# A change to a kernel

A Trainium2 kernel in raw Bass. Each change is traced through the code before it is run; then its result is given, and at the end why.

## The inputs

From the reference program:

~~~python
D_MODEL = 1024
BATCH = 1
SEQ = 1024
DEPTH = 1
DEC_BATCH = 8
DEC_SEQ = 4
PAST_LEN = 1024
PAGE_SIZE = 128
PLE_DIM = 256
GROUP_W = D_MODEL // 4
CONV_W = 3
POOL_WINDOWS = (2, 4, 8, 16)
POOL_GW = GROUP_W // len(POOL_WINDOWS)
POOL_BUF = max(POOL_WINDOWS) - 1
DSA_HEADS = 4
DSA_HD = GROUP_W // DSA_HEADS
IDX_HEADS = 8
IDX_HD = 64
IDX_SCALE = IDX_HEADS ** -0.5 * IDX_HD ** -0.5
TOPK_MAX = 256
DIFF_HEADS = 4
DIFF_VD = GROUP_W // DIFF_HEADS
DIFF_QD = DIFF_VD // 2
D_FF = 2816
Q_BLOCK = 128
EPS = 1e-6
SPLIT_SIZES = (GROUP_W, GROUP_W, GROUP_W,
               GROUP_W,
               DSA_HEADS * DSA_HD, DSA_HD, DSA_HD,
               IDX_HEADS * IDX_HD, IDX_HEADS, IDX_HD,
               DIFF_HEADS * 2 * DIFF_QD, DIFF_HEADS * 2 * DIFF_QD, DIFF_HEADS * DIFF_VD)
D_IN = sum(SPLIT_SIZES)
kernel_name = 'hymba_style_hybrid_decode_step'
~~~

The reference program's inputs, by name, type and shape:

~~~text
x_prompt: float32 [1, 1024, 1024]
x_sample: float32 [8, 4, 1024]
state_conv_a: float32 [1, 8, 2, 256]
state_pool: float32 [1, 8, 15, 256]
state_ffn: float32 [1, 8, 2, 2816]
cache_c_k: float32 [80, 1, 128, 64]
cache_c_v: float32 [80, 1, 128, 64]
cache_c_idx: float32 [80, 1, 128, 64]
cache_d_k: float32 [80, 1, 128, 4, 64]
cache_d_v: float32 [80, 1, 128, 4, 64]
page_table: int32 [8, 8]
p_prompt: float32 [1, 1, 1024, 256]
p_sample: float32 [1, 8, 4, 256]
norm_mix: float32 [1, 1024]
w_in: float32 [1, 1024, 2760]
conv_a: float32 [1, 3, 256]
pool_maps: float32 [1, 4, 64, 64]
pool_scale: float32 [1, 256]
diff_lambda: float32 [1, 4, 32]
diff_subln: float32 [1, 64]
w_out: float32 [1, 1024, 1024]
norm_ffn: float32 [1, 1024]
w_gate: float32 [1, 1024, 2816]
w_up: float32 [1, 1024, 2816]
conv_ffn: float32 [1, 3, 2816]
w_down: float32 [1, 2816, 1024]
norm_ple: float32 [1, 1024]
w_ple_gate: float32 [1, 1024, 1024]
w_ple: float32 [1, 256, 1024]
norm_final: float32 [1024]
~~~

## The kernel

This version passes the check below. Parts that the changes do not touch are left out, as marked.

~~~python
import math
from contextlib import ExitStack
import numpy as np
import concourse.bass as bass
from concourse import mybir
P = 128
D = 1024
KC = D // P
SEQ, DB, DT = 1024, 8, 4
NS = DB * DT
NT = SEQ + NS
TC = NT // 3
QT = SEQ // P
PAST, PAGE = 1024, 128
NPG = PAST // PAGE
NK = PAST + NS
# ... lines 17 to 20 left out
HD = 64
# ... lines 22 to 29 left out
KA, KB, QI, CQ, DK, DQ, CV, DV = 8, 9, 10, 14, 16, 18, 20, 21
# ... lines 31 to 37 left out
TILES = list(range(TOPK // P, QT))
SC_AT = {i: sum((j + 1) * P for j in TILES if j < i) for i in TILES}
SC_S = sum((j + 1) * P for j in TILES)
SC_N = SC_S + NK
NTOP = len(TILES) + 1
# ... lines 43 to 48 left out
    at, out = 0, {}
# ... lines 50 to 59 left out
def build(nc, d):
# ... lines 61 to 63 left out
    with ExitStack() as ctx:
        def sb(name, shape, dt=f32):
            return ctx.enter_context(nc.sbuf_tensor(name, shape, dt))
        def sem(name):
            return ctx.enter_context(nc.semaphore(name))
        arena_at = (nc.sbuf_base + 31) // 32 * 32
        arena = sb("arena", [P, 2 * KC * NT])
        xh = nc.alloc_sbuf_tensor_at("xh", [P, KC, NT], f32r, offset=arena_at)
        xl = nc.alloc_sbuf_tensor_at("xl", [P, KC, NT], f32r, offset=arena_at + 4 * KC * NT)
        taken = [0]
        def carve(n):
            taken[0] += n
            assert taken[0] <= 2 * KC * NT
            return arena[:, taken[0] - n:taken[0]]
        vtok = carve((QT + 1) * 384).rearrange("p (t f) -> p t f", f=384)
        SC = carve(SC_N)
        YF = carve(SC_N)
# ... lines 81 to 87 stand in the diff
        mx = carve(4)
        nm = carve(4)
        sm = carve(4)
        cf = carve(4)
# ... lines 92 to 98 left out
        Z = sb("Z", [P, NZ, NT])
# ... lines 100 to 102 left out
        pages = sb("pages", [P, 3 * 2 * KC * P])
# ... lines 104 to 108 left out
        ones = sb("ones", [P, P])
        ptab = sb("ptab", [1, DB * NPG], i32)
        TN = sb("TN", [P, 3, NT])
        small = sb("small", [P, 40])
        ps = [ctx.enter_context(nc.psum_tensor(f"ps{j}", [P, 4, 512], f32)) for j in range(2)]
        def c_(name, rows=P):
            at, n = CONST[name]
            return cst[0:rows, at:at + n]
# ... lines 117 to 119 left out
        class Chain:
            def __init__(self, eng, name):
                self.eng, self.sem, self.n = eng, sem(name), 0
# ... lines 123 to 138 left out
        w_lo = sem("w_lo_split")
        w_used = sem("w_used")
# ... lines 141 to 144 left out
        def split_lo(dve, n, slot):
            dve.wait_ge(w_hi, n + 1)
            nc.vector.tensor_tensor(wl[:, slot], wr[:, slot], wh[:, slot].bitcast(f32), ALU.subtract).then_inc(w_lo, 1)
        def three_pass(out, w_at, x_at, start, stop):
            for t, (w, x) in enumerate(((wh, xh), (wl, xh), (wh, xl))):
                last = nc.tensor.matmul(out, w_at(w), x_at(x), start=start and t == 0, stop=stop and t == 2)
            return last
        def bank(j):
            return ps[j // 4][:, j % 4]
        class Norm:
            def __init__(self, name, src, gain, split=True):
                self.src, self.gain, self.split = src, p_(gain), split
                self.sq, self.sum, self.stat = sem(name + "_squares"), sem(name + "_sums"), sem(name + "_stat")
                self.std, self.diag, self.bcast = sem(name + "_std"), sem(name + "_diag"), sem(name + "_bcast")
                self.xn, self.hi, self.lo = sem(name + "_scaled"), sem(name + "_hi"), sem(name + "_lo")
                self.rec = sem(name + "_rec")
            def act(self, act, ready):
                for k in range(KC):
# ... lines 163 to 166 left out
                    nc.scalar.activation(dst, self.src(k), ACT.Square).then_inc(self.sq, 1)
                act.wait_ge(self.stat, 1)
                nc.scalar.activation(small[:, 0:QT], bank(0)[:, 0:QT], ACT.Identity, bias=eps[:, :], scale=1.0 / D)
                nc.scalar.activation(small[0:NS, QT:QT + 1], bank(0)[0:NS, QT:QT + 1], ACT.Identity, bias=eps[0:NS, :],
                                     scale=1.0 / D).then_inc(self.std, 1)
                if self.split:
                    for k in range(KC):
                        act.wait_ge(self.xn, k + 1)
                        nc.scalar.activation(xh[:, k], TN[:, 1 + k % 2], ACT.Copy).then_inc(self.hi, 1)
            def dve(self, dve):
                for k in range(1, KC):
# ... lines 178 to 180 left out
                    nc.vector.tensor_tensor(TN[:, 0], TN[:, 0], TN[:, 1 + k % 2], ALU.add).then_inc(self.sum, 1)
                dve.wait_ge(self.rec, 1)
                for t in range(QT):
                    nc.vector.tensor_scalar(TN[:, 0, t * P:(t + 1) * P], c_("ident"), small[:, 10 + t:11 + t], None, ALU.mult)
                nc.vector.tensor_scalar(diag_s[:, :], c_("ident", NS)[:, 0:NS], small[0:NS, 10 + QT:11 + QT], None,
                                        ALU.mult).then_inc(self.diag, 1)
                dve.wait_ge(self.bcast, 1)
                for k in range(KC):
                    if k >= 2:
                        self.wait_row(dve, k)
                    nc.vector.scalar_tensor_tensor(TN[:, 1 + k % 2], self.src(k), self.gain[:, k:k + 1], rstd_bc,
                                                   ALU.mult, ALU.mult).then_inc(self.xn, 1)
                    if self.split:
                        dve.wait_ge(self.hi, k + 1)
                        nc.vector.tensor_tensor(xl[:, k], TN[:, 1 + k % 2], xh[:, k].bitcast(f32),
                                                ALU.subtract).then_inc(self.lo, 1)
            def pool(self, pool):
                pool.wait_ge(self.std, 1)
                nc.gpsimd.tensor_tensor(small[:, 10:10 + QT], small[:, 0:QT], neghalf[:, 0:QT], ALU.pow)
                nc.gpsimd.tensor_tensor(small[0:NS, 10 + QT:11 + QT], small[0:NS, QT:QT + 1], neghalf[0:NS, 0:1],
                                        ALU.pow).then_inc(self.rec, 1)
            def wait_row(self, dve, k):
                if self.split:
                    dve.wait_ge(self.lo, k - 1)
            def pe(self, pe):
                pe.wait_ge(self.sum, KC - 1)
                for t in range(QT + 1):
                    w = P if t < QT else NS
                    last = nc.tensor.matmul(bank(0)[0:w, t:t + 1], TN[:, 0, t * P:t * P + w], ones[:, 0:1],
                                            start=True, stop=True)
                last.then_inc(self.stat, 1)
                pe.wait_ge(self.diag, 1)
                for t in range(QT + 1):
                    w = P if t < QT else NS
                    rhs = TN[:, 0, t * P:(t + 1) * P] if t < QT else diag_s[:, :]
                    last = nc.tensor.matmul(rstd_bc[:, t * P:t * P + w], ones[0:w, :], rhs, start=True, stop=True)
                last.then_inc(self.bcast, 1)
        rstd_bc = ps[1][:, :, :].rearrange("p a b -> p (a b)")[:, 0:NT]
        diag_s = sb("diag_s", [NS, NS])
        eps = sb("eps", [P, 1])
        neghalf = sb("neghalf", [P, QT])
        norm_mix = Norm("norm_mix", lambda k: Z[:, k], "g_mix")
        def project_pe(pe, n, slot, first):
            pe.wait_ge(w_lo, n + 1)
            if not first:
                pe.wait_ge(evac, n - 1)
            for c in range(3):
                for k in range(KC):
                    last = three_pass(ps[slot][:, c, 0:TC], lambda w: w[:, slot, k], lambda x: x[:, k, c * TC:(c + 1) * TC],
                                      k == 0, k == KC - 1)
            last.then_inc(w_used, 1)
        relu = TN[:, 0:2]
        CM = TN[:, 2, 0:SEQ]
        Pb = Z[:, QI:QI + 4].rearrange("p (a b) t -> p a b t", a=2)
        PT = Z[:, CV:CV + 2]
# ... lines 236 to 254 left out
        ITEMS = []
# ... lines 256 to 260 left out
        NI = len(ITEMS)
        PROMPT = ("diff", "dsa")
        FIRST_DSA = ITEMS.index(("dsa", 1, 0))
        def maps_of(n):
            return 1 if ITEMS[n][0] == "dsa" else 2
        def unit(n, m=0):
            return sum(maps_of(a) for a in range(n)) + m
        def tile_no(n):
            return sum(ITEMS[a][0] in PROMPT for a in range(n)) // 4
        def sample_no(n):
            return sum(ITEMS[a][0] not in PROMPT for a in range(n))
        def ends_tile(n):
            return ITEMS[n][0] in PROMPT and ITEMS[n][2] == 3
        qk_mm = sem("logits_product")
        row_max = sem("logits_masked")
        neg_max = sem("negated_maxima")
        exp_done = sem("exponentials")
        combined = sem("maps_combined")
        p_tr = sem("probs_transposed")
        p_cp = sem("probs_copied")
        pv_mm = sem("values_product")
        so_cp = sem("sample_output")
        ss_ready = sem("head_squares")
        head_rstd = sem("head_rstd")
# ... lines 285 to 290 stand in the diff
            for t in range(QT + 1):
                w = P if t < QT else NS
# ... lines 293 to 295 left out
                    last = nc.tensor.transpose(bank(6 + t % 2)[0:w, j * P:(j + 1) * P], Z[:, CV + j, t * P:t * P + w], c_("ident"))
                last.then_inc(v_tr, 1)
        PER_SAMPLE = len(IDX) // DB
        def pe_idx(pe):
            for u, (i, h) in enumerate(IDX):
                if u >= 2:
                    pe.wait_ge(idx_relu, u - 1)
                half = slice(HD * (h % 2), HD * (h % 2) + HD)
                keys = KA if h % 2 else KB
                S = (i + 1) * P
# ... lines 306 to 319 left out
        def pe_logits(pe, n):
            kind, i, h = ITEMS[n]
            for m in range(maps_of(n)):
# ... lines 323 to 326 left out
                if kind in PROMPT:
                    S = (i + 1) * P
# ... lines 329 to 333 left out
                    for a in range(0, S, 512):
                        w = min(512, S - a)
                        last = nc.tensor.matmul(out[:, a:a + w], Z[part, q, i * P:(i + 1) * P], Z[part, k, a:a + w],
# ... lines 337 to 346 stand in the diff
                    if m == 0:
                        pe.wait_ge(c_in[i % 2], 16 * 2 * NPG * (i // 2 + 1))
                    for half in range(1 if m else 2):
                        w = NS if m else 512
                        at = PAST * m + 512 * half
                        dst = out[0:32, half * 512:half * 512 + w]
                        for b in range(2):
                            keys = ka_new[0:HD, :] if m else dsa_pages(i, b)[0:HD, 4 * half:4 * half + 4, 0:P]
# ... lines 355 to 358 left out
        def pe_outputs(pe, n):
            kind, i, h = ITEMS[n]
            pe.wait_ge(p_cp, n + 1)
            pt = PT[:, n % 2]
            if kind in PROMPT:
                if h == 0 and tile_no(n) >= 2:
                    pe.wait_ge(o_cp, tile_no(n) - 1)
                v = P + HD * h if kind == "diff" else 0
                for b in range(i + 1):
                    last = nc.tensor.matmul(bank(6 + tile_no(n) % 2)[:, h * HD:(h + 1) * HD], pt[:, b * P:(b + 1) * P],
                                            vtok[:, b, v:v + HD], start=b == 0, stop=b == i)
            else:
                if (kind, i) == ("sdsa", 0):
                    pe.wait_ge(dmean, 1)
                for c in range(2):
# ... lines 374 to 380 stand in the diff
                            out, p = bank(5)[0:HD, c * 16:c * 16 + 16], pt[0:rows, g * 32 + c * 16:g * 32 + c * 16 + 16]
                        last = nc.tensor.matmul(out, v, p, start=g == 0, stop=g == NPG)
            last.then_inc(pv_mm, 1)
        def pe_transposes(pe, n):
            kind, i, h = ITEMS[n]
            pe.wait_ge(combined, n + 1)
            if n >= 1:
                pe.wait_ge(p_cp, n)
            if n >= 1 and ITEMS[n - 1][0] not in PROMPT:
                pe.wait_ge(so_cp, sample_no(n))
# ... lines 391 to 411 stand in the diff
                last.then_inc(o_tr, 1)
        def act_values(act):
            for t in range(QT + 1):
                w = P if t < QT else NS
                act.wait_ge(v_tr, t + 1)
                nc.scalar.activation(vtok[0:w, t], bank(6 + t % 2)[0:w, 0:384], ACT.Copy).then_inc(v_cp, 1)
        def act_idx(act):
            for u, (i, h) in enumerate(IDX):
                S = (i + 1) * P
# ... lines 421 to 423 left out
                nc.scalar.activation(relu[:, u % 2, 0:S], flat(u % 2)[:, 0:S], ACT.Relu, scale=IDX_SCALE).then_inc(idx_relu, 1)
                if u % (4 * PER_SAMPLE) == 4 * PER_SAMPLE - 1:
                    act_sidx(act, u // (4 * PER_SAMPLE))
        def act_lambda(act):
            act.wait_ge(lam_sum, 1)
            nc.scalar.activation(lamw[:, 2:4], lamw[:, 0:2], ACT.Exp).then_inc(lam_exp, 1)
        def act_maps(act):
            for c in range(2):
                act.wait_ge(maps_mm, c + 1)
                for a in range(3):
                    last = nc.scalar.activation(Z[:, GC + c, a * TC:(a + 1) * TC], bank(3 * c + a)[:, 0:TC], ACT.Copy,
                                                scale=p_("pool_scale")[:, c:c + 1])
# ... lines 436 to 444 stand in the diff
                    o = bank(5)[0:HD, 0:32].rearrange("p (b h t) -> p h b t", b=2, h=4)
                    for h in range(4):
# ... lines 447 to 468 stand in the diff
                        last = nc.scalar.activation(pt[:, b * P:b * P + w], bank(4 + b // 4)[:, 0:w], ACT.Copy)
                else:
                    nc.scalar.activation(pt[:, 0:NPG * 32], bank(4)[:, 0:NPG * 32], ACT.Copy)
                    last = nc.scalar.activation(pt[0:NS, NPG * 32:NPG * 32 + 32], bank(4)[0:NS, NPG * 32:NPG * 32 + 32], ACT.Copy)
# ... lines 473 to 481 stand in the diff
                    dst = Z[:, (PV if kind == "diff" else GH) + j, i * P:(i + 1) * P]
                    last = nc.scalar.activation(dst, src, ACT.Copy, scale=subln[:, :] if kind == "diff" else 1.0)
                last.then_inc(o_cp, 1)
        subln = sb("subln", [P, 1])
        def dve_idx(dve, link):
            for u, (i, h) in enumerate(IDX):
                at, S = SC_AT[i], (i + 1) * P
# ... lines 489 to 492 left out
                nc.vector.scalar_tensor_tensor(SC[:, at:at + S], relu[:, u % 2, 0:S], vtok[:, i, HD + h:HD + h + 1], before,
                                               ALU.mult, ALU.add).then_inc(idx_acc, 1)
# ... lines 495 to 498 left out
        def dve_conv(dve, link, c):
            n = 2 + SEQ + DB * 6
            U, T = scratch[:, 0:n], scratch[:, n:2 * n]
# ... lines 502 to 563 left out
        CNT, POS, SGN, KK, THI, CAND, GE, TLO, NEED, TMAG, THR, RANK, NBIAS = range(13)
        def col(a, j=None, rows=P):
            return tk[0:rows, a] if j is None else tk[0:rows, a, j:j + 1]
        def count(j, src, scalar, op, out):
            at, S, rows = scores(j)
# ... lines 569 to 574 left out
        def top_sign(dve, link, j, part):
            at, S, rows = scores(j)
# ... lines 577 to 593 left out
        signed = sem("magnitudes_set")
# ... lines 595 to 613 left out
        def top_take(dve, n):
            src, T, b = bit_of(n)
            return nc.vector.scalar_tensor_tensor(col(T), col(GE), float(2 ** b), col(T), ALU.mult, ALU.add)
        def top_candidate(dve, n):
            src, T, b = bit_of(n)
# ... lines 619 to 621 left out
        def top_counts(dve, n):
            src, T, b = bit_of(n)
            for t, j in enumerate(DVE_TOP):
                at, S, rows = scores(j)
# ... lines 626 to 629 left out
        def act_counts(act, n):
            src, T, b = bit_of(n)
            act.wait_ge(cand_set, bits_before(n) + 1)
            for t, j in enumerate(ACT_TOP):
                at, S, rows = scores(j)
# ... lines 635 to 637 left out
                nc.scalar.activation(act_junk[:, 0:S], src[:, at:at + S], ACT.Sign, bias=col(NBIAS, j),
                                     accum_out=col(CNT, j)).then_inc(act_counted, 1)
        def top_ties(dve, link, n):
            tiles = range(4) if n == TIES[0] else range(4, NTOP)
            for j in tiles:
                at, S, rows = scores(j)
# ... lines 644 to 656 left out
        def top_mask(dve, link, j):
            at, S, rows = scores(j)
# ... lines 659 to 666 left out
        def top_step(dve, link, n):
            if n == 0:
# ... lines 669 to 671 left out
                dve.wait_ge(signed, NTOP)
# ... lines 673 to 676 left out
                if n == min(MASKS):
                    top_thresholds(dve, link)
                top_mask(dve, link, MASKS[n])
# ... lines 680 to 687 stand in the diff
                src, top = flat(u % 2), mx[:, c + m:c + m + 1]
# ... lines 689 to 703 stand in the diff
            k = maps_of(n)
            if kind not in PROMPT:
# ... lines 706 to 708 left out
            nc.vector.tensor_scalar(nm[0:rows, c:c + k], mx[0:rows, c:c + k], -SCALE[kind], None, ALU.mult).then_inc(neg_max, 1)
        def sum_col(n):
            return 4 * (tile_no(n) % 2) + ITEMS[n][2]
        def dve_item(dve, chain, n):
# ... lines 713 to 716 left out
            S, c = (i + 1) * P, 2 * ((n - 1) % 2)
            if kind:
                dve.wait_ge(exp_done, n)
# ... lines 720 to 726 left out
            if kind == "diff":
                chain.until(inverse)
                ratio = chain.mark(nc.vector.scalar_tensor_tensor(cf[:, c + 1:c + 2], cf[:, c + 1:c + 2], sm[:, c:c + 1],
                                                                  small[:, 32:33], ALU.mult, ALU.mult))
            if last_bit:
                chain.until(compared)
# ... lines 733 to 757 stand in the diff
            tile = tile_no(n)
            dve.wait_ge(pv_mm, n + 1)
            if tile >= 1:
                dve.wait_ge(o_tr, tile)
            heads = lambda x: x.rearrange("p (h d) -> p h d", d=HD)
            o = heads(bank(6 + tile % 2)[:, 0:256])
            a = 4 * (tile % 2)
            inverse = rs4[:, a:a + 4].unsqueeze(2).to_broadcast([P, 4, HD])
            if kind == "diff":
                link(nc.vector.tensor_tensor(heads(ot), o, inverse, ALU.mult))
                link(nc.vector.tensor_tensor(osq, ot, ot, ALU.mult))
                link(nc.vector.tensor_reduce(rs4[:, 8:12], heads(osq), AX.X, ALU.add))
                nc.vector.tensor_scalar(rs4[:, 12:16], rs4[:, 8:12], 1.0 / HD, EPS, ALU.mult, ALU.add).then_inc(ss_ready, 1)
                dve.wait_ge(head_rstd, tile + 1)
                nc.vector.tensor_tensor(heads(yt), heads(ot), rs4[:, 16:20].unsqueeze(2).to_broadcast([P, 4, HD]),
                                        ALU.mult).then_inc(yt_ready, 1)
            else:
                nc.vector.tensor_tensor(heads(yt), o, inverse, ALU.mult).then_inc(yt_ready, 1)
        ex = Z[:, DV + 1]
# ... lines 777 to 790 stand in the diff
        so = Z[:, GH + 1, 512:1024].rearrange("p (b c) -> p b c", b=DB)
# ... lines 792 to 798 stand in the diff
        sidx_mm, sidx_relu, sscore_mm, sscored = sem("sidx_product"), sem("sidx_relu"), sem("sscore_product"), sem("sample_scored")
        dsq, dsum_mm, dmean, drstd, dy = sem("dhead_squares"), sem("dhead_sums"), sem("dhead_means"), sem("dhead_rstd"), sem("dhead_out")
        COLS = [(0, 512), (512, 512), (1024, NS)]
        def load_page(sp, dst, src_of, no, done):
            page = sp.value_load(ptab[0:1, bass.ds(no, 1)], min_val=0, max_val=d["c_pages"].shape[0] - 1)
            sp.dma_start(dst, src_of(bass.ds(page, 1))).then_inc(done, 16)
        def sp_idx_pages(sp):
            sp.wait_ge(pt_in, 16)
            sp.wait_ge(w_used, NZ)
            for b in range(DB):
                if b >= 2:
                    sp.wait_ge(sidx_mm, b - 1)
                for g in range(NPG):
                    load_page(sp, kring[:, b % 2, g], lambda i: d["c_pages"][i, :, 0:P].rearrange("o p c -> p (o c)"),
                              b * NPG + g, k_in[b % 2])
        def item_no(kind, i):
# ... lines 815 to 827 stand in the diff
                if j >= 2:
                    sp.wait_ge(pv_mm, item_no("sdsa", j - 2) + 1)
                for b in range(2):
                    for g in range(NPG):
                        load_page(sp, dsa_pages(j, b)[:, g], lambda i: d["c_pages"][i].rearrange("o p c -> p (o c)"),
                                  (2 * j + b) * NPG + g, c_in[j % 2])
        def act_sample_copies(act):
            act.wait_ge(zeroed, 1)
            act.wait_ge(outs_stored, 16 * 7)
            for h in range(IDXH):
                half = slice(HD * (h % 2), HD * (h % 2) + HD)
                last = nc.scalar.activation(qis[HD:P, :, h], samples(Z[half, QI + h // 2]), ACT.Copy)
            last.then_inc(copied, 1)
            for h in range(4):
                half = slice(HD * (h % 2), HD * (h % 2) + HD)
# ... lines 843 to 853 left out
            nc.scalar.activation(dk_new, Z[:, DK:DK + 2, SEQ:NT], ACT.Copy).then_inc(copied, 1)
# ... lines 855 to 858 left out
        def dve_wsel(dve, link):
            dve.wait_ge(wcol_mm, 1)
            for g in range(2):
                link(nc.vector.tensor_tensor_reduce(out=small[:, 20:28], in0=bank(7)[:, 8 * g:8 * g + 8], in1=c_("hsel"), scale=1.0,
                                                    scalar=0.0, op0=ALU.mult, op1=ALU.add, accum_out=wcol[:, g:g + 1]))
                nc.vector.tensor_scalar(wsel[:, g], c_(f"sel{g}"), wcol[:, g:g + 1], None, ALU.mult).then_inc(wsel_set, 1)
        def pe_sidx(pe, b):
            pe.wait_ge(k_in[b % 2], 16 * NPG * (b // 2 + 1))
            if b == 0:
                pe.wait_ge(copied, 1)
                pe.wait_ge(maps_cp, 2)
                pe.wait_ge(v_cp, QT + 1)
# ... lines 871 to 873 left out
            for j, (a, w) in enumerate(COLS):
                keys = kring[HD:P, b % 2].rearrange("p g c -> p (g c)")[:, a:a + w] if j < 2 else Z[HD:P, KA, SEQ:NT]
# ... lines 876 to 899 left out
        def dve_sdiff_sum(dve, chain):
            dve.wait_ge(so_cp, DB)
            O = so.rearrange("p b (c r) -> p c b r", c=2)
            o = od.rearrange("p (c b t) -> p c b t", c=2, t=DT)
            for h in range(4):
                c, half = h // 2, slice(HD * (h % 2), HD * (h % 2) + HD)
# ... lines 906 to 917 left out
        def pe_sdiff_tail(pe):
            pe.wait_ge(dsq, 1)
            nc.tensor.matmul(bank(5)[:, 0:64], c_("headones"), osqs, start=True, stop=True).then_inc(dsum_mm, 1)
        H = Z[:, 8:16]
        W_OUT = NZ
        W_FF = W_OUT + KC
        W_PLE = W_FF + 3 * FC
        W_PG = W_PLE + 2
# ... lines 926 to 933 left out
        y_hi_cp, y_lo_cp = sem("mixer_hi"), sem("mixer_lo")
# ... lines 935 to 944 left out
        ple_mm, ple_cp = sem("ple_product"), sem("ple_copied")
        s_gate, h_ple = sem("ple_gate"), sem("residual_ple")
        mix_stored = sem("mixer_state_stored")
        y_rows = [sem("y_row0"), sem("y_row1")]
        PP = [Z[:, s] for s in (0, 1, 4, 5, 18, 19, 20, 21)]
        norm_ffn = Norm("norm_ffn", lambda k: H[:, k], "g_ffn")
        norm_ple = Norm("norm_ple", lambda k: H[:, k], "g_ple")
        norm_final = Norm("norm_final", lambda k: H[:, k], "g_final", split=False)
        def hi_next(act, n, load_no=None):
            split_hi(act, n, n % 2, n // 2 + 1 if load_no is None else load_no)
        def act_mixers(act):
            act.wait_ge(dy, 2)
            act.wait_ge(so_cp, sample_no(NI))
            act.wait_ge(o_cp, 2 * QT)
            for k in range(KC):
                nc.scalar.activation(xh[:, k], Z[:, k], ACT.Copy).then_inc(y_hi_cp, 1)
        def dve_mixers(dve):
            for k in range(KC):
                dve.wait_ge(y_hi_cp, k + 1)
                nc.vector.tensor_tensor(xl[:, k], Z[:, k], xh[:, k].bitcast(f32), ALU.subtract).then_inc(y_lo_cp, 1)
        def pool_reload(pool):
            pool.wait_ge(pv_mm, NI)
# ... lines 967 to 979 stand in the diff
                    if ready and c == 0:
                        pe.wait_ge(ready, k + 1)
                    last = three_pass(ps[slot][:, c, 0:TC], lambda w: w[:, slot, k], lambda x: x[:, k, c * TC:(c + 1) * TC],
                                      k == 0, k == KC - 1)
            return last
        def act_out(act):
            for m in range(KC):
                act.wait_ge(w_used, W_OUT + m + 1)
# ... lines 988 to 990 left out
        def dve_out(dve):
            for m in range(KC):
                dve.wait_ge(w_used, W_OUT + m + 1)
                dve.wait_ge(x_again[m], 16)
                nc.vector.tensor_tensor(by_bank(H[:, m]), by_bank(H[:, m]), ps[(W_OUT + m) % 2][:, 0:3, 0:TC], ALU.add).then_inc(h_out, 1)
# ... lines 996 to 1001 left out
        def used_before(n):
            return n + 1 - sum(1 for g in range(GROUPS) for half in range(2) if down_block(g) + half <= n)
        def pe_gate_up(pe, g):
            for f in (2 * g, 2 * g + 1):
                n = gate_block(f)
# ... lines 1007 to 1013 stand in the diff
                block_product(n + 1).then_inc(w_used, 1)
        def pe_down(pe, g):
            pe.wait_ge(a_lo, 2 * g + 2)
            for m in range(KC):
                n = down_block(g) + m // 4
                if m % 4 == 0:
                    pe.wait_ge(w_lo, n + 1)
# ... lines 1021 to 1029 left out
        def act_gate_up(act, g):
            for f in (2 * g, 2 * g + 1):
                n = gate_block(f)
                act.wait_ge(w_used, used_before(n))
# ... lines 1034 to 1043 left out
                act.wait_ge(w_used, used_before(n + 1))
# ... lines 1045 to 1049 left out
        def act_down(act, g):
            for half in range(2):
                act.wait_ge(d_mm, g * KC * 3 + 12 * (half + 1))
# ... lines 1053 to 1081 left out
        def dve_down(dve, g):
            for m in range(KC):
                for c in range(3):
# ... lines 1085 to 1089 left out
                    nc.vector.tensor_tensor(cols, cols, bank(3 + 4 * (v % 2))[:, 0:TC], ALU.add).then_inc(h_ffn, 1)
# ... lines 1091 to 1108 left out
        def pe_ple(pe):
            pe.wait_ge(p_lo, 2)
            pe.wait_ge(h_ffn, ALL_FF)
            for m in range(KC):
                n = W_PLE + m // 4
                pe.wait_ge(w_lo, n + 1)
# ... lines 1115 to 1123 left out
        def act_ple(act):
            for m in range(KC):
                for c in range(3):
                    v = 3 * m + c
                    act.wait_ge(ple_mm, v + 1)
                    nc.scalar.activation(PP[m][:, c * TC:(c + 1) * TC], bank(3 + 4 * (v % 2))[:, 0:TC], ACT.Copy).then_inc(ple_cp, 1)
# ... lines 1130 to 1141 stand in the diff
                if m + 2 < KC:
                    hi_next(act, W_PG + m + 2)
                if m >= 2:
                    act.wait_ge(h_ple, m - 1)
                nc.scalar.activation(by_bank(TN[:, 1 + m % 2]), ps[(W_PG + m) % 2][:, 0:3, 0:TC], ACT.Sigmoid).then_inc(s_gate, 1)
        def dve_ple_gate(dve, link):
            for m in range(KC):
# ... lines 1149 to 1152 left out
                nc.vector.tensor_tensor(H[:, m], H[:, m], TN[:, 1 + m % 2], ALU.add).then_inc(h_ple, 1)
# ... lines 1154 to 1156 left out
        def sp_store(sp):
            for k in range(KC):
                sp.wait_ge(norm_final.xn, k + 1)
                sp.dma_start(d["y"][k], TN[:, 1 + k % 2]).then_inc(y_rows[k % 2], 16)
        block = ctx.enter_context(nc.Block())
        @block.sync
        def _(sp):
            sp.dma_start(cst[:, :], d["consts"]).then_inc(s_const, 16)
            sp.dma_start(par[:, :], d["params"]).then_inc(s_const, 16)
            sp.dma_start(ptab[:, :], d["page_table"]).then_inc(pt_in, 16)
            for k in range(KC):
                sp.dma_start(Z[:, k], d["xT"][k]).then_inc(x_loaded[k], 16)
            for n in range(2):
                sp.dma_start(wr[:, n], d["weights"][n]).then_inc(w_raw[n], 16)
            def load_block(n, slot):
                sp.dma_start(wr[:, slot], d["weights"][bass.ds(n, 1)].rearrange("o p k m -> p (o k) m")).then_inc(w_raw[slot], 16)
            with sp.Fori(1, (NZ - 1) // 2) as j:
                for slot in range(2):
                    sp.wait_ge(w_lo, 2 * j + slot - 1)
                    load_block(2 * j + slot, slot)
            sp.wait_ge(w_lo, NZ - 2)
# ... lines 1178 to 1181 left out
            sp.wait_ge(pv_mm, NI)
            for n in (W_OUT, W_OUT + 1):
                load_block(n, n % 2)
            with sp.Fori((W_OUT + 1) // 2, NW // 2) as j:
                for n, slot in ((2 * j + 1, 1), (2 * j + 2, 0)):
                    sp.wait_ge(w_lo, n - 1)
# ... lines 1188 to 1192 left out
        def _(pool):
# ... lines 1194 to 1203 left out
            for dst, src in outs:
                pool.dma_start(dst, src).then_inc(outs_stored, 16)
# ... lines 1206 to 1220 left out
        def _(act):
            act.wait_ge(ones_set, 1)
            norm_mix.act(act, lambda e, k: e.wait_ge(x_loaded[k], 16))
            for n in range(2):
                split_hi(act, n, n, 1)
            def step(n, slot, load_no):
                act.wait_ge(w_used, n + 1)
                if type(n) is not int or n + 2 < NZ:
                    split_hi(act, n + 2, slot, load_no)
                nc.scalar.activation(z_slot(n), ps[slot][:, 0:3, 0:TC], ACT.Copy).then_inc(evac, 1)
# ... lines 1231 to 1237 left out
            act_values(act)
            act_lambda(act)
# ... lines 1240 to 1246 stand in the diff
            act_mixers(act)
            for n in (W_OUT, W_OUT + 1):
                hi_next(act, n)
            act_out(act)
            norm_ffn.act(act, lambda e, k: e.wait_ge(h_out, k + 1))
# ... lines 1252 to 1258 left out
            norm_ple.act(act, lambda e, k: e.wait_ge(h_ffn, ALL_FF))
# ... lines 1260 to 1263 left out
        def _(dve):
            nc.vector.memset(eps[:, :], EPS)
            nc.vector.memset(neghalf[:, :], -0.5)
            nc.vector.memset(ones[:, :], 1.0).then_inc(ones_set, 1)
# ... lines 1268 to 1283 left out
            dve.wait_ge(v_cp, QT + 1)
            nc.vector.memset(ex[:, 0:768], 0.0).then_inc(zeroed, 1)
            dve.wait_ge(masks_set, 2)
            nc.vector.tensor_scalar(CP, CM[:, SEQ - P:SEQ], BIG, None, ALU.add)
            link(nc.vector.tensor_scalar(newcp, c_("newmask"), BIG, None, ALU.add))
            dve_lambda(dve, link)
            dve_wsel(dve, link)
# ... lines 1291 to 1297 stand in the diff
                if n == TAIL + 2:
                    dve_sdiff_out(dve)
# ... lines 1300 to 1312 left out
            for half in range(2):
                split_lo(dve, W_PG + half, (W_PG + half) % 2)
            dve_ple_gate(dve, link)
            norm_final.dve(dve)
        @block.tensor
# ... lines 1318 to 1326 stand in the diff
            project_pe(pe, NZ - 1, (NZ - 1) % 2, False)
            pe.wait_ge(evac, NZ)
            pe_values(pe)
            pe_maps(pe)
            pe.wait_ge(masks_set, 2)
            pe.wait_ge(v_cp, QT + 1)
            pe_wcol(pe)
            pe.wait_ge(maps_cp, 2)
# ... lines 1335 to 1347 stand in the diff
                    pe_gate_up(pe, g + 1)
                pe_down(pe, g)
            norm_ple.pe(pe)
# ... lines 1351 to 1378 left out
        at, n = CONST[name]
# ... lines 1380 to 1414 left out
        at, n = PARAM[name]
# ... lines 1416 to 1433 left out
def kernel(**inputs):
# ... lines 1435 to 1446 left out
    d_pages = _np.concatenate([dkT, dv.reshape(n_phys, PAGE, 256)], axis=2)
# ... lines 1448 to 1484 left out
~~~

## The check

Each version is built for the chip and then run in the instruction-level simulator with its race detector on. The run must end, and the outputs must be finite and agree with the reference within bounds. A version can fail by a data race, a semaphore race, a deadlock, NaN or inf, wrong values, a read of memory that it has not written, or a refusal by the build. The simulator fills memory that was never written with NaN and refuses most reads of bytes that still belong to an earlier tile.

## Change 1, to the kernel above

~~~diff
--- before.py
+++ after.py
@@ -81,7 +81,9 @@
         YY = YF.bitcast(u16)
         y_hi, y_lo = YY[:, 0:SC_N], YY[:, SC_N:2 * SC_N]
         kring = carve(2 * NPG * PAGE).rearrange("p (s g c) -> p s g c", s=2, c=PAGE)
+        comb_at = taken[0] - 2 * NPG * PAGE
         qis = carve(IDXH * NS).rearrange("p (b h t) -> p b h t", b=DB, h=IDXH)
+        comb = arena[:, comb_at:comb_at + 2 * NT].rearrange("p (a t) -> p a t", a=2)
         wsel = carve(2 * NS).rearrange("p (g t) -> p g t", g=2)
         wcol = carve(2)
         tk = carve(13 * NTOP).rearrange("p (a j) -> p a j", j=NTOP)
@@ -285,6 +287,10 @@
         yt_ready = sem("tile_output")
         o_tr = sem("tile_transposed")
         o_cp = sem("tile_stored")
+        def logits(n, m=0):
+            return Pb[:, n % 2, m if n < FIRST_DSA else n // 2 % 2]
+        def probs(n):
+            return comb[:, n % 2] if n < FIRST_DSA else logits(n)
         def flat(pair, rows=slice(0, P)):
             return ps[pair // 2][rows, 2 * (pair % 2):2 * (pair % 2) + 2].rearrange("p a b -> p (a b)")
         def pe_values(pe):
@@ -337,10 +343,10 @@
                                                 start=True, stop=True)
                 elif kind == "sdiff":
                     if m == 0:
-                        pe.wait_ge(d_in[i % 2], 16 * NPG * (i // 2 + 1))
+                        pe.wait_ge(d_in, 16 * NPG * (i + 1))
                     for half in range(1 if m else 2):
                         for c in range(2):
-                            keys = dk_new[:, c] if m else diff_pages(i, half)[:, :, c * P:(c + 1) * P]
+                            keys = dk_new[:, c] if m else diff_pages(half)[:, :, c * P:(c + 1) * P]
                             w = NS if m else 512
                             last = nc.tensor.matmul(out[0:32, half * 512:half * 512 + w], qdz[:, c, i], keys, start=c == 0, stop=c == 1)
                 else:
@@ -374,7 +380,7 @@
                     for g in range(NPG + 1):
                         rows = P if g < NPG else NS
                         if kind == "sdiff":
-                            v = diff_pages(i, g // 4)[:, g % 4, 256 + c * P:256 + (c + 1) * P] if g < NPG else vtok[0:NS, QT, P + c * P:P + (c + 1) * P]
+                            v = diff_pages(g // 4)[:, g % 4, 256 + c * P:256 + (c + 1) * P] if g < NPG else vtok[0:NS, QT, P + c * P:P + (c + 1) * P]
                             out, p = bank(5)[:, c * 32:c * 32 + 32], pt[0:rows, g * 32:g * 32 + 32]
                         else:
                             v = dsa_pages(i, c)[:, g, P:P + HD] if g < NPG else vtok[0:NS, QT, 0:HD]
@@ -391,21 +397,21 @@
             if kind in PROMPT:
                 for b in range(i + 1):
                     last = nc.tensor.transpose(bank(4 + b // 4)[:, (b % 4) * P:(b % 4 + 1) * P],
-                                               Pb[:, n % 2, 0, b * P:(b + 1) * P], c_("ident"))
+                                               probs(n)[:, b * P:(b + 1) * P], c_("ident"))
             else:
                 for g in range(NPG + 1):
                     w = P if g < NPG else NS
-                    last = nc.tensor.transpose(bank(4)[0:w, g * 32:g * 32 + 32], Pb[0:32, n % 2, 0, g * P:g * P + w], c_("ident", 32)[:, 0:32])
+                    last = nc.tensor.transpose(bank(4)[0:w, g * 32:g * 32 + 32], probs(n)[0:32, g * P:g * P + w], c_("ident", 32)[:, 0:32])
             last.then_inc(p_tr, 1)
         def pe_item(pe, n):
             if n < NI:
                 pe_logits(pe, n)
+            if 0 <= n - 3 < NI:
+                pe_outputs(pe, n - 3)
             if 0 <= n - 2 < NI:
-                pe_outputs(pe, n - 2)
-            if 0 <= n - 1 < NI:
-                pe_transposes(pe, n - 1)
-            if 0 <= n - 4 < NI and ends_tile(n - 4):
-                tile = tile_no(n - 4)
+                pe_transposes(pe, n - 2)
+            if 0 <= n - 5 < NI and ends_tile(n - 5):
+                tile = tile_no(n - 5)
                 pe.wait_ge(yt_ready, tile + 1)
                 for j in range(2):
                     last = nc.tensor.transpose(bank(6 + tile % 2)[:, 256 + j * P:256 + (j + 1) * P], yt[:, j * P:(j + 1) * P], c_("ident"))
@@ -436,9 +442,19 @@
                 last.then_inc(maps_cp, 1)
         SCALE = {"diff": DIFF_SCALE, "sdiff": DIFF_SCALE, "dsa": DSA_SCALE, "sdsa": DSA_SCALE}
         def act_item(act, n):
-            if 0 <= n - 2 < NI and ITEMS[n - 2][0] not in PROMPT:
-                kind, i, h = ITEMS[n - 2]
-                act.wait_ge(pv_mm, n - 1)
+            if n < NI:
+                kind, i, h = ITEMS[n]
+                act.wait_ge(neg_max, n + 1)
+                prompt = kind in PROMPT
+                rows, S = (P, (i + 1) * P) if prompt else (32, NK)
+                for m in range(maps_of(n) if prompt else 1):
+                    col = 2 * (n % 2) + m
+                    p = logits(n, m)[0:rows, 0:S]
+                    last = nc.scalar.activation(p, p, ACT.Exp, bias=nm[0:rows, col:col + 1], scale=SCALE[kind], accum_out=sm[0:rows, col:col + 1])
+                last.then_inc(exp_done, 1)
+            if 0 <= n - 3 < NI and ITEMS[n - 3][0] not in PROMPT:
+                kind, i, h = ITEMS[n - 3]
+                act.wait_ge(pv_mm, n - 2)
                 if kind == "sdiff":
                     last = nc.scalar.activation(so[:, i], bank(5)[:, 0:64], ACT.Copy)
                 else:
@@ -447,22 +463,12 @@
                         half = slice(HD * (h % 2), HD * (h % 2) + HD)
                         last = nc.scalar.activation(samples(Z[half, GH + h // 2])[:, 2 * i:2 * i + 2], o[:, h], ACT.Copy)
                 last.then_inc(so_cp, 1)
-            if n < NI:
-                kind, i, h = ITEMS[n]
-                act.wait_ge(neg_max, n + 1)
-                prompt = kind in PROMPT
-                rows, S = (P, (i + 1) * P) if prompt else (32, NK)
-                for m in range(maps_of(n) if prompt else 1):
-                    col = 2 * (n % 2) + m
-                    p = Pb[0:rows, n % 2, m, 0:S]
-                    last = nc.scalar.activation(p, p, ACT.Exp, bias=nm[0:rows, col:col + 1], scale=SCALE[kind], accum_out=sm[0:rows, col:col + 1])
-                last.then_inc(exp_done, 1)
-            if 0 <= n - 1 < NI:
-                kind, i, h = ITEMS[n - 1]
-                act.wait_ge(p_tr, n)
-                if n - 1 >= 2:
-                    act.wait_ge(pv_mm, n - 2)
-                pt = PT[:, (n - 1) % 2]
+            if 0 <= n - 2 < NI:
+                kind, i, h = ITEMS[n - 2]
+                act.wait_ge(p_tr, n - 1)
+                if n - 2 >= 2:
+                    act.wait_ge(pv_mm, n - 3)
+                pt = PT[:, n % 2]
                 if kind in PROMPT:
                     for b in range(0, i + 1, 4):
                         w = min(4, i + 1 - b) * P
@@ -473,9 +479,9 @@
                 last.then_inc(p_cp, 1)
             if bit_of(n):
                 act_counts(act, n)
-            if 0 <= n - 4 < NI and ends_tile(n - 4):
-                kind, i, h = ITEMS[n - 4]
-                tile = tile_no(n - 4)
+            if 0 <= n - 5 < NI and ends_tile(n - 5):
+                kind, i, h = ITEMS[n - 5]
+                tile = tile_no(n - 5)
                 act.wait_ge(o_tr, tile + 1)
                 for j in range(2):
                     src = bank(6 + tile % 2)[:, 256 + j * P:256 + (j + 1) * P]
@@ -680,8 +686,8 @@
         def dve_maxima(dve, link, n):
             kind, i, h = ITEMS[n]
             c = 2 * (n % 2)
-            if n >= 2:
-                dve.wait_ge(p_tr, n - 1)
+            if n >= FIRST_DSA + 4:
+                dve.wait_ge(p_tr, n - 3)
             for m in range(maps_of(n)):
                 u = unit(n, m)
                 dve.wait_ge(qk_mm, u + 1)
@@ -689,15 +695,15 @@
                 if kind in PROMPT:
                     S = (i + 1) * P
                     mask = causal(i) if kind == "diff" or i not in TILES else SC[:, SC_AT[i]:SC_AT[i] + S]
-                    last = nc.vector.tensor_tensor_reduce(out=Pb[:, n % 2, m, 0:S], in0=src[:, 0:S], in1=mask, scale=1.0,
+                    last = nc.vector.tensor_tensor_reduce(out=logits(n, m)[:, 0:S], in0=src[:, 0:S], in1=mask, scale=1.0,
                                                           scalar=-3e38, op0=ALU.add, op1=ALU.max, accum_out=top)
                 elif m == 1 and kind == "sdiff":
-                    last = nc.vector.tensor_tensor_reduce(out=Pb[0:32, n % 2, 0, PAST:NK], in0=src[0:32, 0:NS],
+                    last = nc.vector.tensor_tensor_reduce(out=logits(n)[0:32, PAST:NK], in0=src[0:32, 0:NS],
                                                           in1=c_("dmask", NS)[:, i * NS:(i + 1) * NS], scale=1.0,
                                                           scalar=-3e38, op0=ALU.add, op1=ALU.max, accum_out=top[0:32])
                 else:
                     at, w = (PAST, NS) if m else (0, PAST)
-                    last = nc.vector.tensor_scalar(Pb[0:32, n % 2, 0, at:at + w], src[0:32, 0:w], 0.0, -3e38, ALU.add, ALU.max,
+                    last = nc.vector.tensor_scalar(logits(n)[0:32, at:at + w], src[0:32, 0:w], 0.0, -3e38, ALU.add, ALU.max,
                                                    accum_out=top[0:32])
                 last.then_inc(row_max, 1)
             dve.wait_ge(row_max, unit(n) + maps_of(n))
@@ -733,25 +739,29 @@
                 taken_bit = chain.mark(top_take(dve, n - 1))
             if kind == "diff":
                 chain.until(ratio)
-                p0, p1 = (Pb[:, (n - 1) % 2, m, 0:S] for m in range(2))
-                nc.vector.scalar_tensor_tensor(p0, p1, cf[:, c + 1:c + 2], p0, ALU.mult, ALU.add).then_inc(combined, 1)
+                if n - 1 >= 2:
+                    dve.wait_ge(p_tr, n - 2)
+                nc.vector.scalar_tensor_tensor(probs(n - 1)[:, 0:S], logits(n - 1, 1)[:, 0:S], cf[:, c + 1:c + 2],
+                                               logits(n - 1, 0)[:, 0:S], ALU.mult, ALU.add).then_inc(combined, 1)
             elif kind == "dsa":
                 a = sum_col(n - 1)
                 nc.vector.reciprocal(rs4[:, a:a + 1], sm[:, c:c + 1]).then_inc(combined, 1)
             elif kind:
-                k, p = cf[0:32, c:c + 1], Pb[0:32, (n - 1) % 2, 0, 0:NK]
+                k = cf[0:32, c:c + 1]
                 link(nc.vector.reciprocal(k, sm[0:32, c:c + 1]))
                 if kind == "sdiff":
                     link(nc.vector.tensor_tensor(k, k, small[0:32, 33:34], ALU.mult))
-                nc.vector.tensor_scalar(p, p, k, None, ALU.mult).then_inc(combined, 1)
+                    if n - 1 >= 2:
+                        dve.wait_ge(p_tr, n - 2)
+                nc.vector.tensor_scalar(probs(n - 1)[0:32, 0:NK], logits(n - 1)[0:32, 0:NK], k, None, ALU.mult).then_inc(combined, 1)
             if last_bit:
                 chain.until(taken_bit)
             if bit_of(n):
                 link(top_candidate(dve, n))
                 top_bias(dve)
                 top_counts(dve, n)
-            if 0 <= n - 3 < NI and ends_tile(n - 3):
-                dve_tile_output(dve, link, n - 3)
+            if 0 <= n - 4 < NI and ends_tile(n - 4):
+                dve_tile_output(dve, link, n - 4)
             top_step(dve, link, n)
         def dve_tile_output(dve, link, n):
             kind, i, h = ITEMS[n]
@@ -777,14 +787,10 @@
         qcz = ex[0:HD, 0:256].rearrange("p (b r) -> p b r", r=32)
         qdz = ex[:, 256:768].rearrange("p (c b r) -> p c b r", c=2, r=32)
         ka_new, dk_new = ex[:, 768:800], ex[:, 800:864].rearrange("p (c t) -> p c t", c=2)
-        kflat = kring.rearrange("p s g c -> p (s g c)")
-        def diff_page(b, g):
-            at = (b % 2) * NPG * 512 + g * 512
-            return pages[:, at:at + 512] if at < 6144 else kflat[:, at - 6144:at - 6144 + 512]
-        def diff_pages(b, half):
-            at = (b % 2) * NPG * 512 + half * 2048
-            x = pages[:, at:at + 2048] if at < 6144 else kflat[:, 0:2048]
-            return x.rearrange("p (g c) -> p g c", c=512)
+        def diff_page(g):
+            return pages[:, g * 512:g * 512 + 512]
+        def diff_pages(half):
+            return pages[:, half * 2048:half * 2048 + 2048].rearrange("p (g c) -> p g c", c=512)
         def dsa_pages(j, b):
             at = ((j % 2) * 2 + b) * NPG * 192
             return pages[:, at:at + NPG * 192].rearrange("p (g c) -> p g c", c=192)
@@ -792,7 +798,7 @@
         od, osqs, omean, orstd = (Z[:, GH, 512 + 64 * a:576 + 64 * a] for a in range(4))
         srelu = PT
         k_in = [sem("idx_pages0"), sem("idx_pages1")]
-        d_in = [sem("diff_pages0"), sem("diff_pages1")]
+        d_in = sem("diff_pages")
         c_in = [sem("dsa_pages0"), sem("dsa_pages1")]
         pt_in = sem("page_table_loaded")
         zeroed, copied, wcol_mm, wsel_set = sem("sample_zeroed"), sem("sample_copied"), sem("wcol_product"), sem("wsel_set")
@@ -815,13 +821,10 @@
             return ITEMS.index((kind, i, 0))
         def sp_diff_pages(sp):
             for b in range(DB):
-                if b == 1:
-                    sp.wait_ge(sidx_mm, DB)
-                    sp.wait_ge(signed, NTOP)
-                if b >= 2:
-                    sp.wait_ge(pv_mm, item_no("sdiff", b - 2) + 1)
+                if b:
+                    sp.wait_ge(pv_mm, item_no("sdiff", b - 1) + 1)
                 for g in range(NPG):
-                    load_page(sp, diff_page(b, g), lambda i: d["d_pages"][i].rearrange("o p c -> p (o c)"), b * NPG + g, d_in[b % 2])
+                    load_page(sp, diff_page(g), lambda i: d["d_pages"][i].rearrange("o p c -> p (o c)"), b * NPG + g, d_in)
         def sp_dsa_pages(sp):
             sp.wait_ge(pv_mm, item_no("sdiff", DB - 1) + 1)
             for j in range(DB // 2):
@@ -967,13 +970,12 @@
             for k in range(KC):
                 pool.dma_start(H[:, k], d["xT"][k]).then_inc(x_again[k], 16)
         def pe_out(pe):
-            pe.wait_ge(y_lo_cp, KC)
             for m in range(KC):
                 n = W_OUT + m
                 pe.wait_ge(w_lo, n + 1)
                 if m >= 2:
                     pe.wait_ge(h_out, m - 1)
-                block_product(n).then_inc(w_used, 1)
+                block_product(n, pe, None if m else y_lo_cp).then_inc(w_used, 1)
         def block_product(n, pe=None, ready=None):
             slot = n % 2
             for k, c in [(k, c) for k in range(KC) for c in range(3)] if ready else [(k, c) for c in range(3) for k in range(KC)]:
@@ -1007,7 +1009,7 @@
                 pe.wait_ge(w_lo, n + 1)
                 if f:
                     pe.wait_ge(g_cp, f)
-                block_product(n).then_inc(w_used, 1)
+                block_product(n, pe, None if f else norm_ffn.lo).then_inc(w_used, 1)
                 pe.wait_ge(w_lo, n + 2)
                 if f:
                     pe.wait_ge(act_mul, f)
@@ -1130,12 +1132,11 @@
                 if m % 4 == 3:
                     hi_next(act, W_PLE + m // 4 + 2)
         def pe_ple_gate(pe):
-            pe.wait_ge(norm_ple.lo, KC)
             for m in range(KC):
                 pe.wait_ge(w_lo, W_PG + m + 1)
                 if m >= 2:
                     pe.wait_ge(s_gate, m - 1)
-                block_product(W_PG + m).then_inc(w_used, 1)
+                block_product(W_PG + m, pe, None if m else norm_ple.lo).then_inc(w_used, 1)
         def act_ple_gate(act):
             for m in range(KC):
                 act.wait_ge(w_used, used_before(W_PLE - 1) + m + 1)
@@ -1240,7 +1241,7 @@
             act_sample_copies(act)
             act_maps(act)
             act_idx(act)
-            for n in range(NI + 5):
+            for n in range(NI + 6):
                 act_item(act, n)
                 if n == TAIL + 1:
                     act_sdiff_tail(act)
@@ -1291,7 +1292,7 @@
             link(nc.vector.memset(tk[:, :, :], 0.0))
             dve_idx(dve, link)
             dve_sscore(dve)
-            for n in range(NI + 5):
+            for n in range(NI + 6):
                 dve_item(dve, chain, n)
                 if n == TAIL:
                     dve_sdiff_sum(dve, chain)
@@ -1318,9 +1319,9 @@
         def _(pe):
             pe.wait_ge(ones_set, 1)
             norm_mix.pe(pe)
-            pe.wait_ge(norm_mix.lo, KC)
             for n in range(2):
-                project_pe(pe, n, n, True)
+                pe.wait_ge(w_lo, n + 1)
+                block_product(n, pe, None if n else norm_mix.lo).then_inc(w_used, 1)
             with pe.Fori(1, (NZ - 1) // 2) as j:
                 for slot in range(2):
                     project_pe(pe, 2 * j + slot, slot, False)
@@ -1335,13 +1336,12 @@
             pe_idx(pe)
             pe_sscore(pe)
             pe.wait_ge(sscored, 1)
-            for n in range(NI + 5):
+            for n in range(NI + 6):
                 if n == TAIL + 1:
                     pe_sdiff_tail(pe)
                 pe_item(pe, n)
             pe_out(pe)
             norm_ffn.pe(pe)
-            pe.wait_ge(norm_ffn.lo, KC)
             pe_gate_up(pe, 0)
             for g in range(GROUPS):
                 if g + 1 < GROUPS:
~~~

### Trace

1. Hunks in order.
- `comb` is a view over `kring` plus the start of `qis`.
- `logits` and `probs` choose buffers.
- `d_in` becomes one semaphore and the diff pages get one buffer.
- Outputs, transposes and tile transposes move one item later (n-3, n-2, n-5).
- In `act_item` the exponential goes first and the copies move later.
- `dve_maxima` waits on `p_tr` only from FIRST_DSA+4.
- The combine writes `probs`, and the tile output moves to n-4.
- `kflat` goes, with the `sidx_mm` and `signed` waits in `sp_diff_pages`.
- `block_product` takes ready semaphores in `pe_out`, `pe_gate_up`, `pe_ple_gate` and the first projections.
- Loops run to NI+6.

2. Extent of `comb`. `kring` is 2*8*128 = 2048 words and `comb` is 2*1056 = 2112, so 64 words fall in `qis`. Could `qis` or `kring` still be live? PE runs `pe_idx` and `pe_sscore` before item 0. The first combine, in `dve_item(1)`, waits `exp_done`, which follows `qk_mm` of item 0. Matmuls complete in program order, so those reads are over. The width needed is NK = 1056 = NT, an exact fit.

3. The removed `signed` wait stood before loads into `pages` and `kring`, which leaves open which of the two the sign step used. `top_step` starts with `if n == 0` and holds `dve.wait_ge(signed, NTOP)`. The first write of `comb` is in `dve_item(1)`, on the same engine. The lines that place the sign work are left out. The printed shape puts it at or near item 0, so this stays a small residue.

4. Logit slots, call FIRST_DSA F. For n < F, item n uses slots (n%2, 0/1).
- Item 2 reuses item 0's slots, which the combine in `dve_item(1)` has already read. The PE now reads `comb` instead, so no PE wait is needed.
- At F, slot (F%2, F//2%2) last held item F-2, combined in `dve_item(F-1)`.
- At F+1 the holder was F-1, combined in `dve_item(F)`.
- At F+4 the slot is item F's again. `p_tr >= n-3 = F+1` means that item F is transposed.

The rotation of four is guarded exactly.

5. `comb` reuse. In `dve_item(n)` the combine writes slot (n-1)%2, last used by item n-3. `dve.wait_ge(p_tr, n - 2)` means item n-3 is transposed. For n-1 of 0 and 1 there is no earlier user. An sdsa item takes no such wait, which is right if it stands at or after F, where `probs` is `logits`. The item list is left out.

6. PT slots. `act_item(n)` copies item n-2 into PT[n%2] after `pv_mm >= n-3`, so item n-4 has been read. `pe_outputs(n-3)` waits `p_cp >= n-2`, signalled by `act_item(n-1)`. Trip n=3: outputs(0) needs `p_cp` 1, from `act_item(2)`, which needs `p_tr` 1 from `pe_item(2)`. In the last trip, n=NI+5, a tile that ends at item NI-1 leaves through n-5 = NI-1; all stages drain.

7. Bank 5. `transposes(k)` after a sample item k-1 waits `so_cp` of k-1, produced by `act_item(k+2)`, which now does the exponential first. That needs `dve_item(k+2)`, whose product is the first part of `pe_item(k+2)`, ahead of the waiting transposes. Its `p_tr` wait is for k-1, already met. No cycle. Outputs(j) write bank 5 after `p_cp` j+1, so the last probabilities there are copied.

8. Diff pages. Sample b loads after `pv_mm` of sample b-1, signalled in `pe_item(x+3)` after the logits there. Samples therefore need a spacing of at least 4 items. Eight samples against 32 diff items fit a spacing of 5, but the list is left out. `d_in` counts 128 per sample, up to 1024; no two samples' loads are in flight together, so every wait asks for a full total.

9. TAIL. After `dve_item(TAIL)`, `dve_sdiff_sum` waits `so_cp >= DB`. For last sdiff x that count comes from `act_item(x+3)`, after an exponential that needs `dve_item(x+3)`. So TAIL >= x+3 is now required, where x+1 sufficed before. TAIL's value is left out; a smaller one would be a deadlock.

10. Tile output. Item e ends a tile: outputs in `pe_item(e+3)`, DVE at e+4, PE transpose and ACT copy at e+5. The `rs4` half is reused no earlier than by item e+5, whose sum would come in `dve_item(e+6)`. Bank 6+tile%2 is guarded by `o_cp`.

11. `block_product` with ready. Interleaving c inside k leaves each bank its own start at k=0 and stop at k=7; the three banks are distinct. In `pe_out`, `y_lo_cp >= 1` follows `act_mixers`, which waits `dy`, `so_cp` and `o_cp`, so banks 4 to 7 are drained.

12. The norms: `rstd_bc` lies in `ps[1]`, and DVE reads it for k=0..7. Can PE write `ps[1]` after only `lo >= 1`? Block 0 uses `ps[0]`. Block 1 follows block 0's wait for all eight lows. Next, W_OUT: the highest slot is DV+1 = 22, so NZ = 23, and W_FF = 31 is odd. If `gate_block(0)` is W_FF, it writes `ps[1]`; W_PG is W_FF + 3*22 + 2 = 99, also odd. The per-k wait alone would let PE write bank 4 while DVE reads it for k=1.

13. What else holds PE there is `pe.wait_ge(w_lo, n + 1)`. For W_PG the `split_lo` calls stand in the DVE program directly before `dve_ple_gate`. If `norm_ple.dve` precedes them, in-order DVE issue plus their completion after its reads closes the case. For W_FF the `split_lo` site is left out. The start shows the same layout: `norm_mix.act` completes before `split_hi` of blocks 0 and 1, so `w_lo` trails the norm. If instead W_FF's low half is split inside `dve_out`, the two accesses are unordered.

14. Weighing. The pipeline shift, slot rotation and page reuse agree at every printed wait. The riskiest new access is PE's write of `ps[1]` in the first gate block against DVE's read of `rstd_bc`, closed only by `pe.wait_ge(w_lo, n + 1)` if the split follows the norm. After it come TAIL and the sample spacing. No printed line proves a failure, so the forecast is a narrow pass, with a data race as the main alternative.

Verdict before the run: it passes the check (chance of passing: 56 in 100).

### Result

The version failed with a data race.

~~~text
PsumBankConflict: PSUM bank conflict (core 0): PE WRITE(ps1) and the earlier DVE READ(ps1) both use PSUM bank 4, partitions 0-31, and nothing orders them: the earlier instruction is DVE instruction #1174 and engine PE is only synchronized with DVE instructions through #1173.
Prior Instruction I-6731 : DVE TensorScalarPtr out=[dt.float32@TN_set+2112:[[3168, 128], [1, 1056]]] in=[dt.float32@Z_set+9504:[[24288, 128], [1, 1056]], dt.float32@par_set+9:[[763, 128], [1, 1]], dt.float32@ps1_set:[[2048, 128], [1, 1056]]] op0=AluOpType.mult reverse0=False op1=AluOpType.mult reverse1=False apply_transpose=False is_tensor_scalar_addr=False is_scalar_tensor_tensor=True is_tensor_tensor_scan=False negate_second_output=False  update:S[norm_ffn_scaled]++1
Current Instruction I-10987 :  PE Matmult wait:S[norm_ffn_lo]>=1 out=[dt.float32@ps1_set:[[2048, 128], [1, 352]]] in=[dt.float32r@xh_49_set:[[8448, 128], [1, 352]], dt.float32r@wh_54_set+1024:[[2048, 128], [1, 128]]] start_tensor_calc=True stop_tensor_calc=False tile_size=(128, 128) tile_position=(0, 0) 
~~~

## Trying a fix

Step 12 found it: PE's `norm_ffn_lo >= 1` write of `ps1` bank 4 is W_FF's first product; DVE's unordered read (`TN+2112`, `Z+9504`) is `norm_ffn`'s k=1 scaling with `rstd_bc`. Block 99 under `norm_ple` has the same slip. Both need the broadcast outside their first pair.

~~~diff
--- before.py
+++ after.py
@@ -161,4 +161,5 @@
                 self.xn, self.hi, self.lo = sem(name + "_scaled"), sem(name + "_hi"), sem(name + "_lo")
                 self.rec = sem(name + "_rec")
+                self.rstd = rstd_ps0 if name in ("norm_ffn", "norm_ple") else rstd_bc
             def act(self, act, ready):
                 for k in range(KC):
@@ -191,5 +192,5 @@
                     if k >= 2:
                         self.wait_row(dve, k)
-                    nc.vector.scalar_tensor_tensor(TN[:, 1 + k % 2], self.src(k), self.gain[:, k:k + 1], rstd_bc,
+                    nc.vector.scalar_tensor_tensor(TN[:, 1 + k % 2], self.src(k), self.gain[:, k:k + 1], self.rstd,
                                                    ALU.mult, ALU.mult).then_inc(self.xn, 1)
                     if self.split:
@@ -216,7 +217,8 @@
                     w = P if t < QT else NS
                     rhs = TN[:, 0, t * P:(t + 1) * P] if t < QT else diag_s[:, :]
-                    last = nc.tensor.matmul(rstd_bc[:, t * P:t * P + w], ones[0:w, :], rhs, start=True, stop=True)
+                    last = nc.tensor.matmul(self.rstd[:, t * P:t * P + w], ones[0:w, :], rhs, start=True, stop=True)
                 last.then_inc(self.bcast, 1)
         rstd_bc = ps[1][:, :, :].rearrange("p a b -> p (a b)")[:, 0:NT]
+        rstd_ps0 = ps[0][:, :, :].rearrange("p a b -> p (a b)")[:, 0:NT]
         diag_s = sb("diag_s", [NS, NS])
         eps = sb("eps", [P, 1])
~~~

Blocks 31 and 99 write banks 4 to 6 while DVE reads banks 0 to 2. The next block returns to `ps[0]` only after all eight `lo` counts. The broadcast overwrites the statistics in bank 0, but `std`, `rec` and `diag` put ACT's reads first. Residual risks are a left-out user of `ps[0]` around these norms and a second fault in code the run had not reached. A pass is likely. Chance of passing: 85 in 100.

The patched version passed the check.

The run bears out the cure: the broadcasts of `norm_ffn` and `norm_ple` now lie in `ps[0]`, and no wait was added, though nothing was run on a chip. "Block 99 under `norm_ple` has the same slip" is not borne out. The DVE program issues `split_lo` for `W_PG` directly before `dve_ple_gate`, whose products need the output of `norm_ple`. So `norm_ple.dve`, whose call is left out, has to come earlier, and the wait for `w_lo` before block 99 already follows its reads. The run reported only `norm_ffn`, and the `norm_ple` half of the patch was not tested alone. "Both need the broadcast outside their first pair" is too strong as well: for `norm_ffn` the old full wait would also serve, and `norm_ple` has the order just described. Nothing printed is given up.

## Why change 1 failed

The deciding rule is the Trainium skill's PSUM page: two engines must be ordered per bank and quadrant. Before the change `pe.wait_ge(norm_ffn.lo, KC)` supplied that order, since each `lo` follows its scaling on DVE. A chip could be harmed: the page reports `PSUM_COLLISION` and wrong data for readers, and without a collision the later scalings would read products as factors (not run).

The trace in hindsight. Step 13 went wrong for W_FF; its argument for W_PG holds. Step 12 had the exact pair. Step 13 then leaned on `pe.wait_ge(w_lo, n + 1)` by analogy with the start, where the first weight splits follow `norm_mix`.

The printed code argues against that analogy. Weights are split two blocks ahead: `step` waits `w_used` for n, then calls `split_hi(act, n + 2, slot, load_no)`. `act_out` and `dve_out` likewise wait `w_used, W_OUT + m + 1`, and `act_out(act)` precedes `norm_ffn.act`. W_FF is W_OUT + 8, two past the output block of m = 6, so its split likely falls inside the output phase. The message confirms that `w_lo` gave no later DVE order.

Step 14 still named this access the riskiest and kept the condition on the split, but its "No printed line proves a failure" let an unproven protection carry the forecast to a pass. The removed full wait was visible in the diff. The doubts about TAIL and sample spacing were no faults: the patched version keeps both as the change left them. Step 6 has a slip without effect on the result: at n = NI+5, n-5 is NI, so a tile that ends at item NI-1 leaves one trip earlier, at n = NI+4.

To carry over. When a wait for all chunks becomes one wait per chunk, list every buffer the full wait protected, including a PSUM operand read by every chunk, and check whether the consumer's output banks overlap it. A weight semaphore closes that only if the weight split is shown to come after the last such read.
